# Deeper weight staging in the output-mixing phase, with a signature tidy-up in the spectrum phase

A Trainium2 kernel in raw Bass, reviewed for correctness before it was run.

## The reference

~~~python
import math
import jax, jax.numpy as jnp
from jax import lax
import numpy as np
D_MODEL = 1024
BATCH = 1
SEQ = 256
DEPTH = 1
DEC_BATCH = 1
DEC_SEQ = 2048
PAST_LEN = 128
ATT_HEADS = 8
KV_HEADS = 2
HEAD_DIM = 64
GQA_GROUP = ATT_HEADS // KV_HEADS
ATT_W = ATT_HEADS * HEAD_DIM
WINDOW = 128
BLOCK = 128
N_BUCKETS = 32
MAX_DIST = 128
HY_CH = D_MODEL - ATT_W
SHORT_K = 3
FILTER_HIDDEN = 64
N_BANDS = 16
POS_DIM = 1 + 2 * N_BANDS
FAST_DECAY_PCT = 0.3
SLOW_DECAY_PCT = 1.5
DECAY_TARGET = 1e-2
IN_W = 3 * HY_CH + (ATT_HEADS + 2 * KV_HEADS) * HEAD_DIM
D_FF = -(-8 * D_MODEL // (3 * 256)) * 256
EPS = 1e-6
kernel_name = "hymba_style_hyena_window_gqa_encoder"
def rms_norm(x, g):
    xf = x.astype(jnp.float32)
    y = xf * lax.rsqrt(jnp.mean(xf * xf, axis=-1, keepdims=True) + EPS)
    return (y * g.astype(jnp.float32)).astype(x.dtype)
def short_conv(u, w, b):
    up = jnp.pad(u, ((0, 0), (1, 1), (0, 0)))
    return up[:, :-2] * w[0] + up[:, 1:-1] * w[1] + up[:, 2:] * w[2] + b
def implicit_filter(L, f_w1, f_b1, f_freq, f_w2, f_b2, f_w3):
    f32 = jnp.float32
    t_idx = jnp.arange(L, dtype=f32)[:, None]
    t_norm = t_idx / max(L - 1, 1)
    bands = jnp.linspace(1e-4, N_BANDS - 1, N_BANDS, dtype=f32)
    w = (2.0 * math.pi) * t_idx * bands[None, :] / L
    z = jnp.concatenate([t_norm, jnp.cos(w), -jnp.sin(w)], axis=-1)
    freq = f_freq.astype(f32)
    h = jnp.sin(freq * (z @ f_w1.astype(f32) + f_b1.astype(f32)))
    h = jnp.sin(freq * (h @ f_w2.astype(f32) + f_b2.astype(f32)))
    h = h @ f_w3.astype(f32)
    min_decay = math.log(DECAY_TARGET) / FAST_DECAY_PCT
    max_decay = math.log(DECAY_TARGET) / SLOW_DECAY_PCT
    deltas = jnp.linspace(min_decay, max_decay, HY_CH, dtype=f32)
    decay = jnp.exp(-t_norm * jnp.abs(deltas)[None, :])
    h = h.reshape(L, 2, HY_CH) * decay[:, None, :]
    return h[:, 0], h[:, 1]
def bidir_long_conv(u, h_f, h_b, d_skip):
    B, L, C = u.shape
    uf = u.astype(jnp.float32)
    k = jnp.concatenate([h_f, jnp.zeros((1, C), jnp.float32), h_b[:0:-1]], axis=0)
    U = jnp.fft.rfft(uf, n=2 * L, axis=1)
    K = jnp.fft.rfft(k, axis=0)
    y = jnp.fft.irfft(U * K[None], n=2 * L, axis=1)[:, :L]
    return y + uf * d_skip.astype(jnp.float32)
def hyena_mixer(u, conv_w, conv_b, f_w1, f_b1, f_freq, f_w2, f_b2, f_w3, hy_skip):
    L = u.shape[1]
    uc = short_conv(u, conv_w, conv_b)
    x0, x1, v = jnp.split(uc, 3, axis=-1)
    h_f, h_b = implicit_filter(L, f_w1, f_b1, f_freq, f_w2, f_b2, f_w3)
    y = bidir_long_conv(x1 * v, h_f, h_b, hy_skip)
    return (x0.astype(jnp.float32) * y).astype(u.dtype)
def t5_bucket(rel):
    nb2 = N_BUCKETS // 2
    max_exact = nb2 // 2
    ret = jnp.where(rel > 0, nb2, 0)
    n = jnp.abs(rel)
    large = max_exact + (jnp.log(jnp.maximum(n, 1).astype(jnp.float32) / max_exact)
                         / math.log(MAX_DIST / max_exact) * (nb2 - max_exact)).astype(jnp.int32)
    large = jnp.minimum(large, nb2 - 1)
    return ret + jnp.where(n < max_exact, n, large)
def band_bias_and_mask(L, rel_bias):
    nb = L // BLOCK
    i = jnp.arange(BLOCK)[:, None]
    j = jnp.arange(3 * BLOCK)[None, :]
    rel = j - BLOCK - i
    bias = rel_bias.astype(jnp.float32)[t5_bucket(rel)]
    bias = bias.transpose(2, 0, 1).reshape(KV_HEADS, GQA_GROUP, BLOCK, 3 * BLOCK)
    kpos = jnp.arange(nb)[:, None, None] * BLOCK + j[None] - BLOCK
    mask = (jnp.abs(rel) <= WINDOW)[None] & (kpos >= 0) & (kpos < L)
    return bias, mask
def to_band(t, L):
    B, _, H, D = t.shape
    nb = L // BLOCK
    tp = jnp.pad(t, ((0, 0), (BLOCK, BLOCK), (0, 0), (0, 0)))
    return jnp.concatenate(
        [tp[:, s * BLOCK: s * BLOCK + L].reshape(B, nb, BLOCK, H, D) for s in range(3)], axis=2)
def window_gqa(q, k, v, q_gain, k_gain, sink, rel_bias):
    B, L = q.shape[0], q.shape[1]
    nb = L // BLOCK
    q = rms_norm(q.reshape(B, L, ATT_HEADS, HEAD_DIM), q_gain).astype(jnp.float32)
    k = rms_norm(k.reshape(B, L, KV_HEADS, HEAD_DIM), k_gain).astype(jnp.float32)
    v = v.reshape(B, L, KV_HEADS, HEAD_DIM).astype(jnp.float32)
    qb = q.reshape(B, nb, BLOCK, KV_HEADS, GQA_GROUP, HEAD_DIM)
    kb = to_band(k, L)
    vb = to_band(v, L)
    bias, mask = band_bias_and_mask(L, rel_bias)
    s = jnp.einsum('bnqhgd,bnkhd->bnhgqk', qb, kb) * (HEAD_DIM ** -0.5) + bias
    s = jnp.where(mask[None, :, None, None], s, -jnp.inf)
    sk = sink.astype(jnp.float32).reshape(KV_HEADS, GQA_GROUP)[None, None, :, :, None]
    m = jnp.maximum(jnp.max(s, axis=-1), sk)
    p = jnp.exp(s - m[..., None])
    denom = jnp.sum(p, axis=-1) + jnp.exp(sk - m)
    o = jnp.einsum('bnhgqk,bnkhd->bnqhgd', p, vb) / jnp.moveaxis(denom, -1, 2)[..., None]
    return o.reshape(B, L, ATT_W)
def encoder_layer(x, norm1, w_in, conv_w, conv_b, f_w1, f_b1, f_freq, f_w2, f_b2, f_w3,
                  hy_skip, q_gain, k_gain, sink, rel_bias, hy_gain, at_gain, w_out,
                  norm2, w_gate_up, w_down):
    xn = rms_norm(x, norm1)
    proj = xn @ w_in
    hy_in = proj[..., :3 * HY_CH]
    o = 3 * HY_CH
    q = proj[..., o:o + ATT_W]
    k = proj[..., o + ATT_W:o + ATT_W + KV_HEADS * HEAD_DIM]
    v = proj[..., o + ATT_W + KV_HEADS * HEAD_DIM:]
    y_hy = hyena_mixer(hy_in, conv_w, conv_b, f_w1, f_b1, f_freq, f_w2, f_b2, f_w3, hy_skip)
    y_at = window_gqa(q, k, v, q_gain, k_gain, sink, rel_bias).astype(x.dtype)
    mixed = jnp.concatenate([rms_norm(y_hy, hy_gain), rms_norm(y_at, at_gain)], axis=-1)
    h = x + mixed @ w_out
    gu = rms_norm(h, norm2) @ w_gate_up
    gate, up = jnp.split(gu, 2, axis=-1)
    return h + (jax.nn.silu(gate) * up) @ w_down
def setup_inputs(seed: int = 0) -> dict:
    key = jax.random.key(seed)
    ks = jax.random.split(key, 24)
    nrm = lambda k, shape, s: jax.random.normal(k, shape, jnp.float32) * s
    return {
        "x_prompt": nrm(ks[0], (BATCH, SEQ, D_MODEL), 1.0),
        "x_sample": nrm(ks[1], (DEC_BATCH, DEC_SEQ, D_MODEL), 1.0),
        "norm1": 1.0 + nrm(ks[2], (DEPTH, D_MODEL), 0.02),
        "w_in": nrm(ks[3], (DEPTH, D_MODEL, IN_W), D_MODEL ** -0.5),
        "conv_w": nrm(ks[4], (DEPTH, SHORT_K, 3 * HY_CH), SHORT_K ** -0.5),
        "conv_b": nrm(ks[5], (DEPTH, 3 * HY_CH), 0.02),
        "f_w1": nrm(ks[6], (DEPTH, POS_DIM, FILTER_HIDDEN), POS_DIM ** -0.5),
        "f_b1": nrm(ks[7], (DEPTH, FILTER_HIDDEN), 0.02),
        "f_freq": 1.0 + nrm(ks[8], (DEPTH, FILTER_HIDDEN), 0.02),
        "f_w2": nrm(ks[9], (DEPTH, FILTER_HIDDEN, FILTER_HIDDEN), FILTER_HIDDEN ** -0.5),
        "f_b2": nrm(ks[10], (DEPTH, FILTER_HIDDEN), 0.02),
        "f_w3": nrm(ks[11], (DEPTH, FILTER_HIDDEN, 2 * HY_CH), FILTER_HIDDEN ** -0.5),
        "hy_skip": nrm(ks[12], (DEPTH, HY_CH), 1.0),
        "q_gain": 1.0 + nrm(ks[13], (DEPTH, HEAD_DIM), 0.02),
        "k_gain": 1.0 + nrm(ks[14], (DEPTH, HEAD_DIM), 0.02),
        "sink": nrm(ks[15], (DEPTH, ATT_HEADS), 0.5),
        "rel_bias": nrm(ks[16], (N_BUCKETS, ATT_HEADS), 0.5),
        "hy_gain": 1.0 + nrm(ks[17], (DEPTH, HY_CH), 0.02),
        "at_gain": 1.0 + nrm(ks[18], (DEPTH, ATT_W), 0.02),
        "w_out": nrm(ks[19], (DEPTH, D_MODEL, D_MODEL), D_MODEL ** -0.5),
        "norm2": 1.0 + nrm(ks[20], (DEPTH, D_MODEL), 0.02),
        "w_gate_up": nrm(ks[21], (DEPTH, D_MODEL, 2 * D_FF), D_MODEL ** -0.5),
        "w_down": nrm(ks[22], (DEPTH, D_FF, D_MODEL), D_FF ** -0.5),
    }
def reference(x_prompt, x_sample, norm1, w_in, conv_w, conv_b, f_w1, f_b1, f_freq, f_w2,
              f_b2, f_w3, hy_skip, q_gain, k_gain, sink, rel_bias, hy_gain, at_gain, w_out,
              norm2, w_gate_up, w_down):
    y_prompt = x_prompt
    y_sample = x_sample
    for l in range(DEPTH):
        layer_args = (norm1[l], w_in[l], conv_w[l], conv_b[l], f_w1[l], f_b1[l], f_freq[l],
                      f_w2[l], f_b2[l], f_w3[l], hy_skip[l], q_gain[l], k_gain[l], sink[l],
                      rel_bias, hy_gain[l], at_gain[l], w_out[l], norm2[l], w_gate_up[l],
                      w_down[l])
        y_prompt = encoder_layer(y_prompt, *layer_args)
        y_sample = encoder_layer(y_sample, *layer_args)
    return (y_prompt, y_sample)
_drawn_inputs = setup_inputs
def setup_inputs(seed=0):
    import zlib
    import numpy as np
    out = dict(_drawn_inputs(seed))
    spreads = {}
    factors = {'conv_b': 3.008,
     'f_b1': 3.137,
     'f_freq': 5.406,
     'f_b2': 2.736,
     'q_gain': 5.386,
     'k_gain': 5.625,
     'sink': 8.0,
     'hy_gain': 5.013,
     'at_gain': 5.449,
     'norm2': 5.226}
    for name, (base, spread) in spreads.items():
        noise = np.random.default_rng([zlib.crc32(name.encode()), seed]).standard_normal(out[name].shape)
        drawn = base * np.exp(spread * noise) if base else spread * noise
        out[name] = __import__('jax').numpy.asarray(drawn.astype(out[name].dtype))
    for name, factor in factors.items():
        out[name] = (out[name] * factor).astype(out[name].dtype)
    return out
~~~

## The kernel before

This version passed the check below.

Parts that the change does not touch are left out, as marked.

~~~python
from contextlib import ExitStack
import concourse.bass as bass
from concourse import mybir
P = 128
D = 1024
KT = D // P
LS, LP = 2048, 256
T = LS + LP
NTT = T // P
CH = 384
NCH = T // CH
HY = 512
CT = HY // P
HEADS, KVH, HD = 8, 2, 64
FF = 2816
FT = FF // P
N1, N2 = 128, 16
NOCT = P // 8
EPS = 1e-6
NEG = -1e30
TWO_PI_HI = 6.28125
TWO_PI_LO = 0.0019353071795864769
ROUNDER = 12582912.0
F32 = mybir.dt.float32
F32R = mybir.dt.float32r
ACT = mybir.ActivationFunctionType
ALU = mybir.AluOpType
AX_X = mybir.AxisListType.X
ds = bass.ds
def scratch(nc, name, shape):
    return nc.dram_tensor(name, shape, F32, kind="Internal").ap()
class Room:
# ... lines 33 to 35 left out
    def sb(self, name, shape, dt=F32):
        return self.ctx.enter_context(self.nc.sbuf_tensor(f"{self.tag}_{name}", shape, dt))
    def ps(self, name, shape):
        return self.ctx.enter_context(self.nc.psum_tensor(f"{self.tag}_{name}", shape, F32))
    def sem(self, name):
        self.own.append(self.ctx.enter_context(self.nc.semaphore(f"{self.tag}_{name}")))
# ... lines 42 to 44 left out
    def dma_sem(self, name):
        return self.nc.alloc_semaphore(f"{self.tag}_{name}")
# ... lines 47 to 326 left out
def project(nc, x, w_in, norm1, conv, gains, block_ones, ident_in, u_dram, x0_dram, qk_dram, v_dram):
    with ExitStack() as ctx:
# ... lines 329 to 365 left out
        TPC = CH // P
        HU = 3 * CT
        with nc.Block() as block:
# ... lines 369 to 542 left out
            def _(dve):
# ... lines 544 to 574 left out
                for n in range(HU):
# ... lines 576 to 582 left out
                    for k, (a, b) in enumerate(((0, 0), (2304, 2), (256, 0), (2306, 2))):
                        o = slice(0, LS) if b == 0 else slice(LS, T)
                        size = LS if b == 0 else LP
                        if k >= 2:
                            dve.wait_ge(tapped, 4 * n + k - 1)
                        dve.scalar_tensor_tensor(c[:, o], row[:, a:a + size], w[:, 0:1] if k < 2 else w[:, 2:3], c[:, o], ALU.mult, ALU.add).then_inc(tapped, 1)
                    if typ == 1:
                        dve.wait_ge(tapped, 4 * n + 4)
                        dve.tensor_tensor(c1[:], c1[:], c2[:], ALU.mult).then_inc(gated, 1)
                for m in range(5 * NCH):
                    n = HU + m // NCH
# ... lines 594 to 600 left out
                    g = gq[:, 0:1] if m < 4 * NCH else gq[:, 1:2]
                    dve.scalar_tensor_tensor(oc[:, m % 2, :], qc[:, m % 4, :], g, rt[:, m % 2, :], ALU.mult, ALU.mult).then_inc(normed, 1)
        r.clear()
def u_rows(nc, u_dram, x0_dram, skip, ident_in, fwd, p_fwd, p_inv, kp_dram, a_dram, yt):
    with ExitStack() as ctx:
        r = Room(nc, ctx, "ur")
        NG = 3
        GT = NTT // NG
# ... lines 609 to 634 left out
        with nc.Block() as block:
# ... lines 636 to 656 left out
            def _(pool):
# ... lines 658 to 664 left out
                def step(t, s, b):
                    bring(t + 2, s)
                    pool.wait_ge(spectral, 2 * t + 2)
                    pool.dma_start(table[:, s].rearrange("p a b -> p (a b)"), tile(fwd, t + 2)).then_inc(table_in[s], 16)
                pool.wait_ge(u_in[0], 16)
# ... lines 670 to 681 left out
            def _(pe):
# ... lines 683 to 689 left out
                def step(t, s, b):
# ... lines 691 to 693 left out
                    for c in range(2):
                        at_least(pe, (copied_a, copied_v)[c], t - 1)
                        o = slice(c * P, (c + 1) * P)
                        triple(pe, spec[:, s, c, :], (table[:, s, 0, o], table[:, s, 1, o]), (uhi[:, s], ulo[:, s]), True, True).then_inc(spectral, 1)
                turn_tile(0, 0, 0)
                paired(pe, N2, step)
# ... lines 700 to 702 left out
                for k in range(2):
                    for c in range(2):
                        pe.wait_ge((copied_a, copied_v)[c], N2 - 1 + k)
                        for n in range(2):
                            o = slice(c * LP + k * P, c * LP + (k + 1) * P)
                            last = triple(pe, spec[:, k, c, :], (ptable[:, n, 0, o], ptable[:, n, 1, o]), (uhi[:, n], ulo[:, n]), n == 0, n == 1)
                        last.then_inc(spectral, 1)
                pe.wait_ge(y_low, 1)
                for k in range(CT):
                    o = slice(k * P, (k + 1) * P)
                    for i in range(4):
                        last = triple(pe, back[:, k, :], (yhi[:, i // 2, i % 2, o], ylo[:, i // 2, i % 2, o]),
                                      (pinv[:, i // 2, i % 2, 0], pinv[:, i // 2, i % 2, 1]), i == 0, i == 3)
                last.then_inc(returned, 1)
            @block.scalar
            def _(act):
# ... lines 719 to 722 left out
                def step(t, s, b):
                    high(t + 1, 1 - s)
                    at_least(act, stored[s], 16 * b)
                    act.wait_ge(spectral, 2 * t + 1)
                    act.copy(out[:, s, 0:HY], spec[:, s, 0, :]).then_inc(copied_a, 1)
                high(0, 0)
                paired(act, N2, step)
                high(N2 + 1, 1)
                act.wait_ge(product, 4)
                act.copy(yhi[:], yf[:]).then_inc(y_high, 1)
            @block.vector
            def _(dve):
                def low(t, s):
                    dve.wait_ge(u_high, t + 1)
                    dve.tensor_tensor(ulo[:, s], turn[:, s, :], uhi[:, s].bitcast(F32), ALU.subtract).then_inc(u_low, 1)
                def step(t, s, b):
                    low(t + 1, 1 - s)
                    at_least(dve, stored[s], 16 * b)
                    dve.wait_ge(spectral, 2 * t + 2)
                    dve.tensor_copy(out[:, s, HY:2 * HY], spec[:, s, 1, :]).then_inc(copied_v, 1)
                low(0, 0)
                paired(dve, N2, step)
                low(N2 + 1, 1)
                dve.wait_ge(consts, 16 * 4)
                dve.wait_ge(spectral, 2 * N2 + 4)
                for k in range(2):
                    for c, dst in enumerate((pa, pb)):
                        by = kp[:, k, c:c + 1, :].to_broadcast([P, 2, HY])
                        last = dve.tensor_tensor(dst[:, k], spec[:, k], by, ALU.mult)
                        last.then_inc(product, 1) if k and c else None
                dve.wait_ge(product, 1)
                dve.tensor_tensor(yf[:, :, 0, :], pa[:, :, 0, :], pb[:, :, 1, :], ALU.subtract).then_inc(product, 1)
                dve.tensor_tensor(yf[:, :, 1, :], pa[:, :, 1, :], pb[:, :, 0, :], ALU.add).then_inc(product, 1)
                dve.tensor_tensor(up[:], u[:, :, LS:T], sk[:].rearrange("p (k o) -> p k o", o=1).to_broadcast([P, CT, LP]), ALU.mult).then_inc(product, 1)
                dve.wait_ge(y_high, 1)
                dve.tensor_tensor(ylo[:], yf[:], yhi[:].bitcast(F32), ALU.subtract).then_inc(y_low, 1)
                dve.wait_ge(product, 4)
                dve.wait_ge(returned, 1)
                dve.tensor_tensor(up[:], up[:], back[:], ALU.add).then_inc(gated, 1)
                dve.wait_ge(gated, 1)
                dve.tensor_tensor(yt[:, 0:CT, LS:T], up[:], x0p[:], ALU.mult).then_inc(gated, 1)
        r.clear()
def spectrum_product(nc, dft16, a_dram, k_dram, z_dram):
    with ExitStack() as ctx:
# ... lines 767 to 777 left out
        out = r.sb("out", [P, 2, 2 * HY])
        spec = r.ps("spec", [P, 2, 2, 512])
        back = r.ps("back", [P, 2, 2, 512])
        tables, a_in, k_in, stored = r.dma_sem("tables"), r.sems("a_in", 2), r.sems("k_in", 2), r.dma_sems("stored", 2)
        a_high, a_low, spectral, product, summed = (r.sem(n) for n in ("a_high", "a_low", "spectral", "product", "summed"))
        y_high, y_low, returned, copied = (r.sem(n) for n in ("y_high", "y_low", "returned", "copied"))
        with nc.Block() as block:
            @block.sync
            def _(sp):
                def load(t, s, b):
                    at_least(sp, a_low, t - 1)
                    sp.dma_start(a[:, s].rearrange("p q c -> p (q c)"), a_dram[:, ds(t * 8, 8), :]).then_inc(a_in[s], 16)
                    at_least(sp, product, 2 * t - 2)
                    sp.dma_start(k[:, s].rearrange("p q c -> p (q c)"), tile(k_dram, t)).then_inc(k_in[s], 16)
                paired(sp, NOCT, load)
            @block.gpsimd
            def _(pool):
                pool.dma_start(g[:], dft16).then_inc(tables, 16)
                def add(t, s):
                    pool.wait_ge(product, 2 * t + 2)
                    at_least(pool, y_low, t - 1)
                    pool.tensor_tensor(yf[:, s, 0, :], pa[:, s, 0, :], pb[:, s, 1, :], ALU.subtract).then_inc(summed, 1)
                    pool.tensor_tensor(yf[:, s, 1, :], pa[:, s, 1, :], pb[:, s, 0, :], ALU.add).then_inc(summed, 1)
                def store(t, s):
                    pool.wait_ge(copied, 2 * t + 2)
                    pool.dma_start(tile(z_dram, t), out[:, s, :]).then_inc(stored[s], 16)
                def step(t, s, b):
                    add(t + 2, s)
                    store(t, s)
                add(0, 0)
                add(1, 1)
                paired(pool, NOCT - 2, step)
                store(NOCT - 2, 0)
                store(NOCT - 1, 1)
                for s in range(2):
                    pool.wait_ge(stored[s], 8 * NOCT)
            @block.tensor
            def _(pe):
                pe.wait_ge(tables, 16)
                def parts(t, out_bank, x, signs, done, sem):
                    for c in range(2):
                        for n, (m, q) in enumerate(signs[c]):
                            last = triple(pe, out_bank[:, c, :], (g[:, m, 0], g[:, m, 1]), (x[0][:, q], x[1][:, q]), n == 0, n == 1)
                        last.then_inc(sem, 1)
                def forward(t, s):
                    pe.wait_ge(a_low, t + 1)
                    at_least(pe, product, 2 * t - 2)
                    parts(t, spec[:, s], (ahi[:, s], alo[:, s]), (((0, 0), (2, 1)), ((1, 0), (0, 1))), None, spectral)
                def inverse(t, s):
                    pe.wait_ge(y_low, t + 1)
                    at_least(pe, copied, 2 * t - 2)
                    parts(t, back[:, s], (yhi[:, s], ylo[:, s]), (((0, 0), (1, 1)), ((2, 0), (0, 1))), None, returned)
                def step(t, s, b):
                    forward(t + 2, s)
                    inverse(t, s)
                forward(0, 0)
                forward(1, 1)
                paired(pe, NOCT - 2, step)
                inverse(NOCT - 2, 0)
                inverse(NOCT - 1, 1)
            @block.scalar
            def _(act):
                def a_part(t, s, b):
                    act.wait_ge(a_in[s], 16 * b + 16)
                    at_least(act, spectral, 2 * t - 2)
                    act.copy(ahi[:, s], a[:, s]).then_inc(a_high, 1)
                def y_part(t, s):
                    act.wait_ge(summed, 2 * t + 2)
                    at_least(act, returned, 2 * t - 2)
                    act.copy(yhi[:, s], yf[:, s]).then_inc(y_high, 1)
                def copy_out(t, s, b):
                    at_least(act, stored[s], 16 * b)
                    for c in range(2):
                        act.wait_ge(returned, 2 * t + c + 1)
                        act.copy(out[:, s, c * HY:(c + 1) * HY], back[:, s, c, :]).then_inc(copied, 1)
                def step(t, s, b, ahead=3):
                    if ahead >= 3:
                        a_part(t + 3, 1 - s, b + 1 + s)
                    if ahead >= 1:
                        y_part(t + 1, 1 - s)
                    copy_out(t, s, b)
                a_part(0, 0, 0)
                a_part(1, 1, 0)
                a_part(2, 0, 1)
                y_part(0, 0)
                paired(act, NOCT - 4, step)
                for t in range(NOCT - 4, NOCT):
                    step(t, t % 2, t // 2, NOCT - 1 - t)
            @block.vector
            def _(dve):
                def a_part(t, s):
                    dve.wait_ge(a_high, t + 1)
                    dve.tensor_tensor(alo[:, s], a[:, s], ahi[:, s].bitcast(F32), ALU.subtract).then_inc(a_low, 1)
                def multiply(t, s, b):
                    dve.wait_ge(spectral, 2 * t + 2)
                    dve.wait_ge(k_in[s], 16 * b + 16)
                    at_least(dve, summed, 2 * t - 2)
                    for c, dst in enumerate((pa, pb)):
                        by = k[:, s, c:c + 1, :].to_broadcast([P, 2, HY])
                        dve.tensor_tensor(dst[:, s], spec[:, s], by, ALU.mult).then_inc(product, 1)
                def y_part(t, s):
                    dve.wait_ge(y_high, t + 1)
                    dve.tensor_tensor(ylo[:, s], yf[:, s], yhi[:, s].bitcast(F32), ALU.subtract).then_inc(y_low, 1)
                def step(t, s, b, ahead=3):
                    if ahead >= 3:
# ... lines 883 to 896 left out
def inverse_rows(nc, inv, z_dram, x0_dram, skip, ident_in, yt):
    with ExitStack() as ctx:
# ... lines 899 to 914 left out
        with nc.Block() as block:
# ... lines 916 to 928 left out
            def _(pool):
                pool.wait_ge(consts, 32)
                def step(t, s, b):
                    at_least(pool, summed, t - 1)
                    pool.dma_start(table[:, s].rearrange("p a b c -> p (a b c)"), tile(inv, t)).then_inc(table_in[s], 16)
                    at_least(pool, added, t - 1)
                    pool.tensor_tensor(us[:, s], yt[:, CT:2 * CT, ds(t * P, P)], sk[:].rearrange("p (k o) -> p k o", o=1).to_broadcast([P, CT, P]), ALU.mult).then_inc(skipped, 1)
                paired(pool, N2, step)
            @block.tensor
            def _(pe):
# ... lines 939 to 945 left out
                def turn(t, s):
                    pe.wait_ge(rows_out, t + 1)
                    at_least(pe, added, t - 1)
                    for k in range(CT):
                        last = pe.transpose(back[:, s, k, :], rows[:, s, k * P:(k + 1) * P], ident[:])
                    last.then_inc(returned, 1)
                def step(t, s, b):
                    multiply(t + 1, 1 - s, b + s)
# ... lines 954 to 978 left out
            def _(dve):
                def low(t, s):
                    dve.wait_ge(z_high, t + 1)
                    dve.tensor_tensor(zlo[:, s], z[:, s], zhi[:, s].bitcast(F32), ALU.subtract).then_inc(z_low, 1)
                def finish(t, s, b):
                    dve.wait_ge(x0_in[s], 16 * b + 16)
                    dve.wait_ge(returned, t + 1)
                    dve.wait_ge(skipped, t + 1)
                    dve.tensor_tensor(ys[:, s], us[:, s], back[:, s], ALU.add).then_inc(added, 1)
                    dve.wait_ge(added, t + 1)
                    dve.tensor_tensor(yt[:, 0:CT, ds(t, N1, N2)], ys[:, s], x0[:, :, ds(t * P, P)], ALU.mult).then_inc(gated, 1)
                def step(t, s, b):
                    low(t + 2, s)
# ... lines 992 to 998 left out
def bias_rows(nc, rel_bias, onehot, flip, ident_in, qk_dram, v_dram, r_dram, bias, ks2, vs2):
    with ExitStack() as ctx:
# ... lines 1001 to 1014 left out
        NV = (NTT + 3) // 4
        with nc.Block() as block:
# ... lines 1017 to 1056 left out
            def _(dve):
# ... lines 1058 to 1060 left out
                for i in range(NV):
                    n = min(4, NTT - 4 * i)
                    dve.wait_ge(v_high, i + 1)
                    dve.tensor_tensor(vs2[:, 1, 4 * i:4 * i + n, :], turn[:, i % 2, 0:n * P].rearrange("p (t c) -> p t c", t=n),
                                      vs2[:, 0, 4 * i:4 * i + n, :].bitcast(F32), ALU.subtract).then_inc(v_low, 1)
                dve.wait_ge(k_high, 1)
                dve.tensor_tensor(ks2[:, 1, :], k[:], ks2[:, 0, :].bitcast(F32), ALU.subtract).then_inc(k_low, 1)
# ... lines 1068 to 1071 left out
def attend(nc, sink, ident_in, qk_dram, bias, ks2, vs2, yt):
    NS = LS // P
# ... lines 1074 to 1085 left out
    with ExitStack() as ctx:
# ... lines 1087 to 1108 left out
        def run(engine, step, first):
# ... lines 1110 to 1115 left out
            for n in range(NS - 2, NTT):
                step(n, n % 2, n // 2)
        def is_last(n, back=0):
            return isinstance(n, int) and n >= NTT - 1 - back
        def is_first(n):
            return isinstance(n, int) and n == 0
        with nc.Block() as block:
# ... lines 1123 to 1137 left out
            def _(pool):
# ... lines 1139 to 1142 left out
                def bring_v(n, s, free):
                    k0, nk, _ = ends(n)
                    at_least(pool, weighted, free)
                    pool.dma_start(vs[:, s, :, 0:nk, :], vs2[:, :, ds(k0, nk), :]).then_inc(v_in[s], 16)
                def scale(n, s, half):
                    nk = ends(n)[1]
                    h = slice(4 * half, 4 * half + 4)
                    pool.wait_ge(inverted, 2 * n + half + 1)
                    rd = stat[:, s, 5, h].rearrange("p (h o) -> p h o", o=1).to_broadcast([P, 4, P])
                    for kb in range(nk):
                        part = prob[:, s, h, kb * P:(kb + 1) * P]
                        pool.tensor_tensor(part, part, rd, ALU.mult).then_inc(scaled, 1)
                def first():
                    bring_k(0, 0)
# ... lines 1157 to 1219 left out
            def _(act):
# ... lines 1221 to 1257 left out
                def out_half(n, half, units):
                    rows = slice(64 * half, 64 * half + 64)
                    act.wait_ge(weighted, units)
                    cols = ds(n * P, P)
                    act.copy(yt[rows, CT:2 * CT, cols], acc[rows, half, :].rearrange("p (j c) -> p j c", j=4)).then_inc(done, 1)
                run(act, step, first)
            @block.vector
            def _(dve):
                dve.wait_ge(consts, 32)
                def q_part(n, s):
                    dve.wait_ge(q_high, n + 1)
                    dve.tensor_tensor(qlo[:, s], q[:, s], qhi[:, s].bitcast(F32), ALU.subtract).then_inc(q_low, 1)
                def bias_head(n, s, h):
                    _, nk, o = ends(n)
# ... lines 1272 to 1275 left out
                    dve.wait_ge(biased, 8 * n + h + 1)
                    dve.tensor_scalar(stat[:, s, 1, h:h + 1], stat[:, s, 0, h:h + 1], sk[:, h:h + 1], -1.0, ALU.max, ALU.mult).then_inc(negated, 1)
                    if h % 4 == 3:
                        a = slice(h - 3, h + 1)
                        dve.wait_ge(negated, 8 * n + h + 1)
                        dve.tensor_tensor(stat[:, s, 3, a], sk[:, a], stat[:, s, 1, a], ALU.add).then_inc(shifted, 1)
                def denominators(n, s, half):
                    a = slice(4 * half, 4 * half + 4)
                    dve.wait_ge(sunk, 2 * n + half + 1)
                    dve.wait_ge(raised, 8 * n + 4 * half + 4)
                    dve.tensor_tensor(stat[:, s, 4, a], stat[:, s, 2, a], stat[:, s, 3, a], ALU.add).then_inc(totalled, 1)
                    dve.wait_ge(totalled, 2 * n + half + 1)
                    dve.reciprocal(stat[:, s, 5, a], stat[:, s, 4, a]).then_inc(inverted, 1)
                def first():
                    q_part(0, 0)
                    q_part(1, 1)
                    for h in range(HEADS):
                        bias_head(0, 0, h)
                    for half in range(2):
                        denominators(0, 0, half)
                def step(n, s, m):
                    nk = ends(n)[1]
                    for i in range(2 * nk):
                        if i == 1 and not is_first(n):
                            denominators(n, s, 1)
                        if i == nk + 1 and not is_last(n):
                            denominators(n + 1, 1 - s, 0)
                        dve.wait_ge(p_high, units_before(n) + i + 1)
                        dve.tensor_tensor(plo[:, i % 2, :], turn[:, i % 2, :], phi[:, i % 2, :].bitcast(F32), ALU.subtract).then_inc(p_low, 1)
                        if not is_last(n):
                            for h in heads_after(i, nk):
                                bias_head(n + 1, 1 - s, h)
                        if i == 2 and not is_last(n, 1):
                            q_part(n + 2, s)
                run(dve, step, first)
        r.clear()
def mix_out(nc, x, w_hy, w_at, hy_gain, at_gain, h_dram, yt):
    with ExitStack() as ctx:
        r = Room(nc, ctx, "mo")
        raw = r.sb("raw", [P, 2, D])
        whi = r.sb("whi", [P, KT, D], F32R)
        wlo = r.sb("wlo", [P, KT, D], F32R)
        gain = r.sb("gain", [P, KT])
        ones = r.sb("ones", [P, 2])
        x_in = r.sb("x_in", [P, 2, D])
        h = r.sb("h", [P, 2, D])
        yhi = r.sb("yhi", [P, 2, KT, P], F32R)
        ylo = r.sb("ylo", [P, 2, KT, P], F32R)
        sq = r.sb("sq", [P, 2, KT, P])
        sq4 = r.sb("sq4", [P, 2, 2, P])
        stat = r.sb("stat", [P, 2, 4])
        acc = r.ps("acc", [P, 2, 2, 512])
        sums = r.ps("sums", [P, 2, 512])
        consts, set_up, w_in, w_high, w_low = r.sem("consts"), r.sem("set_up"), r.sems("w_in", 2), r.sem("w_high"), r.sem("w_low")
        xs_in, stored = r.sems("xs_in", 2), r.dma_sems("stored", 2)
        y_high, y_low, squared, summed, rooted, inverted = (r.sem(n) for n in ("y_high", "y_low", "squared", "summed", "rooted", "inverted"))
        gathered, mixed, first_added, added = r.sem("gathered"), r.sem("mixed"), r.sem("first_added"), r.sem("added")
        with nc.Block() as block:
            @block.sync
            def _(sp):
                for i, g in enumerate((hy_gain, at_gain)):
                    sp.dma_start(gain[:, 4 * i:4 * i + 4], g).then_inc(consts, 16)
                for k in range(KT):
                    if k >= 2:
                        sp.wait_ge(w_low, k - 1)
                    sp.dma_start(raw[:, k % 2, :], (w_hy if k < CT else w_at)[:, k % CT, :]).then_inc(w_in[k % 2], 16)
                def load(t, s, b):
                    at_least(sp, added, 2 * t - 2)
                    sp.dma_start(x_in[:, s, :], tile(x, t)).then_inc(xs_in[s], 16)
                paired(sp, NTT, load)
            @block.gpsimd
            def _(pool):
                def store(t, s, b):
                    pool.wait_ge(added, 2 * t + 2)
                    pool.dma_start(tile(h_dram, t), h[:, s, :]).then_inc(stored[s], 16)
                paired(pool, NTT, store)
                for s in range(2):
                    pool.wait_ge(stored[s], 8 * NTT)
            @block.tensor
            def _(pe):
                pe.wait_ge(set_up, 2)
                def step(t, s, b):
                    pe.wait_ge(gathered, t + 1)
                    at_least(pe, rooted, t - 1)
                    for m in range(2):
                        last = pe.matmul(sums[:, s, m:m + 1], sq4[:, s, m, :], ones[:, 0:1], start=True, stop=True)
                    last.then_inc(summed, 1)
                    pe.wait_ge(y_low, t + 1)
                    for half in range(2):
                        at_least(pe, added, 2 * t - 1 + half)
                        for m in range(2):
                            for k in range(CT * m, CT * m + CT):
                                o = slice(512 * half, 512 * half + 512)
                                if isinstance(t, int) and t == 0 and half == 0:
                                    pe.wait_ge(w_low, k + 1)
                                last = triple(pe, acc[:, half, m, :], (yhi[:, s, k, :], ylo[:, s, k, :]), (whi[:, k, o], wlo[:, k, o]), k == CT * m, k == CT * m + CT - 1)
                        last.then_inc(mixed, 1)
                paired(pe, NTT, step)
            @block.scalar
            def _(act):
                act.wait_ge(consts, 32)
                def y_part(t, s):
                    cols = yt[:, :, ds(t * P, P)]
                    at_least(act, mixed, 2 * t - 2)
                    at_least(act, gathered, t - 1)
                    act.copy(yhi[:, s], cols).then_inc(y_high, 1)
                    act.activation(sq[:, s], cols, ACT.Square).then_inc(squared, 1)
                y_part(0, 0)
                for k in range(KT):
                    act.wait_ge(w_in[k % 2], 16 * (k // 2 + 1))
                    act.activation(whi[:, k, :], raw[:, k % 2, :], ACT.Identity, scale=gain[:, k:k + 1]).then_inc(w_high, 1)
                act.wait_ge(set_up, 2)
                def step(t, s, b, more=True):
                    act.wait_ge(summed, t + 1)
                    at_least(act, added, 2 * t - 2)
                    act.activation(stat[:, s, 0:2], sums[:, s, 0:2], ACT.Sqrt, scale=1.0 / HY, bias=ones[:, 1:2]).then_inc(rooted, 1)
                    if more:
                        y_part(t + 1, 1 - s)
                paired(act, NTT - 2, step)
                step(NTT - 2, 0, 0)
                step(NTT - 1, 1, 0, False)
            @block.vector
            def _(dve):
                dve.memset(ones[:, 0:1], 1.0).then_inc(set_up, 1)
                dve.memset(ones[:, 1:2], EPS).then_inc(set_up, 1)
                def y_part(t, s):
                    dve.wait_ge(y_high, t + 1)
                    dve.tensor_tensor(ylo[:, s], yt[:, :, ds(t * P, P)], yhi[:, s].bitcast(F32), ALU.subtract).then_inc(y_low, 1)
                    dve.wait_ge(squared, t + 1)
                    at_least(dve, summed, t - 1)
                    dve.tensor_reduce(sq4[:, s], sq[:, s].rearrange("p (m k) c -> p m c k", m=2), AX_X, ALU.add).then_inc(gathered, 1)
                y_part(0, 0)
                dve.wait_ge(consts, 32)
                for k in range(KT):
                    dve.wait_ge(w_high, k + 1)
                    dve.scalar_tensor_tensor(wlo[:, k, :], raw[:, k % 2, :], gain[:, k:k + 1], whi[:, k, :].bitcast(F32), ALU.mult, ALU.subtract).then_inc(w_low, 1)
                def step(t, s, b, more=True):
                    if more:
                        y_part(t + 1, 1 - s)
                    dve.wait_ge(rooted, t + 1)
                    dve.reciprocal(stat[:, s, 2:4], stat[:, s, 0:2]).then_inc(inverted, 1)
                    dve.wait_ge(inverted, t + 1)
                    dve.wait_ge(xs_in[s], 16 * b + 16)
                    at_least(dve, stored[s], 16 * b)
                    for half in range(2):
                        o = slice(512 * half, 512 * half + 512)
                        dve.wait_ge(mixed, 2 * t + half + 1)
                        dve.scalar_tensor_tensor(h[:, s, o], acc[:, half, 0, :], stat[:, s, 2:3], x_in[:, s, o], ALU.mult, ALU.add).then_inc(first_added, 1)
                        dve.wait_ge(first_added, 2 * t + half + 1)
                        dve.scalar_tensor_tensor(h[:, s, o], acc[:, half, 1, :], stat[:, s, 3:4], h[:, s, o], ALU.mult, ALU.add).then_inc(added, 1)
                paired(dve, NTT - 2, step)
                step(NTT - 2, 0, NTT // 2 - 1)
                step(NTT - 1, 1, NTT // 2 - 1, False)
        r.clear()
def feed_forward(nc, h_dram, norm2, w_gate_up, w_down, ident_in, y):
    G, GT = 3, NTT // 3
    GC = GT * P
    NC = FT // 2
    NV = 2 * GT
    with ExitStack() as ctx:
        r = Room(nc, ctx, "ff")
        ident = r.sb("ident", [P, P])
        gbc = r.sb("gbc", [P, D])
        eps = r.sb("eps", [P, 1])
        xhi = r.sb("xhi", [P, KT, GC], F32R)
        xlo = r.sb("xlo", [P, KT, GC], F32R)
        h = r.sb("h", [P, GT, D])
        raw = r.sb("raw", [P, 2, 2, KT, P])
        whi = r.sb("whi", [P, 2, 2, KT, P], F32R)
        wlo = r.sb("wlo", [P, 2, 2, KT, P], F32R)
        draw = r.sb("draw", [P, 2, D])
        dhi = r.sb("dhi", [P, 2, D], F32R)
        dlo = r.sb("dlo", [P, 2, D], F32R)
        ahi = r.sb("ahi", [P, 2, 2, GC], F32R)
        alo = r.sb("alo", [P, 2, 2, GC], F32R)
# ... lines 1451 to 1481 left out
        with nc.Block() as block:
            @block.sync
            def _(sp):
                sp.dma_start(ident[:], ident_in).then_inc(consts, 16)
                sp.dma_start(gbc[:], norm2.partition_broadcast(P)).then_inc(consts, 16)
                def load_tile(f, p, n):
                    gate, up = (f * P, f * P + FF) if isinstance(f, int) else (sp.snap(f * P), sp.snap(f * P + FF))
                    sp.wait_ge(w_low, W0 + n - 1)
                    sp.dma_start(raw[:, p, 0], w_gate_up[:, :, ds(gate, P)]).then_inc(gate_in[p], 16)
                    sp.dma_start(raw[:, p, 1], w_gate_up[:, :, ds(up, P)]).then_inc(gate_in[p], 16)
                def load_down(c, n):
                    row = c * 2 if isinstance(c, int) else sp.snap(c * 2)
# ... lines 1494 to 1522 left out
            def _(pe):
# ... lines 1524 to 1545 left out
                def tile_half(f, p, t):
                    if t == 0:
                        pe.wait_ge(w_low, W0 + f + 1)
                    pe.wait_ge(gated, GA0 + 2 * f + t - 1)
                    for m in range(2):
# ... lines 1551 to 1572 left out
            def _(act):
                act.wait_ge(set_up, 1)
                def tile_high(f, p, half):
                    act.wait_ge(gate_in[p], 32 * half + 32)
                    act.wait_ge(hidden, H0 + 2 * f - 2)
                    act.copy(whi[:, p], raw[:, p]).then_inc(w_high, 1)
                tile_high(0, 0, 0)
                def tokens(g):
                    for j in range(GT + 1):
                        n = GT * g + j
                        if j < GT:
# ... lines 1584 to 1586 left out
                            act.wait_ge(squared, n + 1)
                            act.activation(stat[:, j % 2, 1:2], stat[:, j % 2, 0:1], ACT.Sqrt, scale=1.0 / D, bias=eps[:]).then_inc(rooted, 1)
                        if j:
                            for q in range(2):
                                act.wait_ge(turned, T0 + 2 * n - 1 + q)
                                act.copy(xhi[:, 4 * q:4 * q + 4, (j - 1) * P:j * P], down[:, (2 * j - 2 + q) % 4, :].rearrange("p (k c) -> p k c", k=4)).then_inc(x_high, 1)
                def tile_step(g, c, par, p):
# ... lines 1594 to 1599 left out
                    for t in range(2):
# ... lines 1601 to 1603 left out
                        act.wait_ge(lowered, L0 + NV * c - NV)
                        act.copy(ahi[:, par, p, t * CH:(t + 1) * CH], prod[:, t, :]).then_inc(a_high, 1)
                groups(act, tokens, tile_step, lambda g, c, par: None, lambda g, c: tokens(g + 1))
            @block.vector
            def _(dve):
                dve.nop().then_inc(w_low, W0)
                dve.nop().then_inc(d_low, D0)
                dve.nop().then_inc(gated, GA0)
                dve.nop().then_inc(added, A0)
                dve.memset(eps[:], EPS).then_inc(set_up, 1)
                def tile_low(f, p):
                    dve.wait_ge(w_high, f + 1)
                    dve.tensor_tensor(wlo[:, p], raw[:, p], whi[:, p].bitcast(F32), ALU.subtract).then_inc(w_low, 1)
                tile_low(0, 0)
                dve.wait_ge(consts, 32)
                def norm(g, j):
# ... lines 1620 to 1622 left out
                    dve.wait_ge(inverted, n + 1)
                    dve.scalar_tensor_tensor(xs[:, j % 2, :], h[:, j, :], stat[:, j % 2, 2:3], gbc[:], ALU.mult, ALU.mult).then_inc(scaled, 1)
                def tokens(g, normed=0):
                    for j in range(GT + 1):
# ... lines 1627 to 1629 left out
                        if j:
                            for q in range(2):
                                o = (slice(None), slice(4 * q, 4 * q + 4), slice((j - 1) * P, j * P))
                                dve.wait_ge(x_high, 2 * n - 1 + q)
                                dve.tensor_tensor(xlo[o], down[:, (2 * j - 2 + q) % 4, :].rearrange("p (k c) -> p k c", k=4), xhi[o].bitcast(F32), ALU.subtract).then_inc(x_low, 1)
                def tile_step(g, c, par, p):
                    f = 2 * c + p
                    if p:
                        dve.wait_ge(d_high, c + 1)
                        dve.tensor_tensor(dlo[:], draw[:], dhi[:].bitcast(F32), ALU.subtract).then_inc(d_low, 1)
                    tile_low(f + 1, 1 - p)
                    for t in range(2):
                        dve.wait_ge(bent, 2 * f + t + 1)
                        dve.tensor_tensor(prod[:, t, :], silu[:, t, :], acc[:, t, 1, 0:CH], ALU.mult).then_inc(gated, 1)
                        dve.wait_ge(a_high, 2 * f + t + 1)
                        o = slice(t * CH, (t + 1) * CH)
                        dve.tensor_tensor(alo[:, par, p, o], prod[:, t, :], ahi[:, par, p, o].bitcast(F32), ALU.subtract).then_inc(a_low, 1)
                def chunk_step(g, c, par, turn_over=False):
                    for v in range(NV):
# ... lines 1649 to 1658 left out
def build(nc, given, y):
# ... lines 1660 to 1670 left out
    with ExitStack() as ctx:
        yt = ctx.enter_context(nc.sbuf_tensor("yt", [P, KT, T], F32))
# ... lines 1673 to 1737 left out
def kernel(**inputs):
# ... lines 1739 to 1744 left out
    laid = {
        "x": np.concatenate([a["x_sample"][0], a["x_prompt"][0]], axis=0),
        "w_in": a["w_in"][0], "norm1": a["norm1"][0], "conv": conv,
        "gains": np.stack([np.tile(a["q_gain"][0], 2), np.tile(a["k_gain"][0], 2)], axis=1),
# ... lines 1749 to 1759 left out
    given = {k: nc.dram_tensor(k, v.shape, F32, kind="ExternalInput").ap() for k, v in arrays.items()}
    y = nc.dram_tensor("y", (T, D), F32, kind="ExternalOutput").ap()
# ... lines 1762 to 1765 left out
~~~

## The change

The mixing phase loads eight weight row-blocks, scales them by their gains and splits each into high and low parts before the token loop. The staging buffer `raw` grows from two slots to four, with one arrival semaphore per slot, so that the sync queue can issue four loads before it must wait for a slot. The scalar and vector engines follow the same slot numbering. In the spectrum phase the helper `parts` loses two parameters that it never used.

~~~diff
--- before.py
+++ after.py
@@ -813,21 +813,21 @@
                     pool.wait_ge(stored[s], 8 * NOCT)
             @block.tensor
             def _(pe):
                 pe.wait_ge(tables, 16)
-                def parts(t, out_bank, x, signs, done, sem):
+                def parts(out_bank, x, signs, sem):
                     for c in range(2):
                         for n, (m, q) in enumerate(signs[c]):
                             last = triple(pe, out_bank[:, c, :], (g[:, m, 0], g[:, m, 1]), (x[0][:, q], x[1][:, q]), n == 0, n == 1)
                         last.then_inc(sem, 1)
                 def forward(t, s):
                     pe.wait_ge(a_low, t + 1)
                     at_least(pe, product, 2 * t - 2)
-                    parts(t, spec[:, s], (ahi[:, s], alo[:, s]), (((0, 0), (2, 1)), ((1, 0), (0, 1))), None, spectral)
+                    parts(spec[:, s], (ahi[:, s], alo[:, s]), (((0, 0), (2, 1)), ((1, 0), (0, 1))), spectral)
                 def inverse(t, s):
                     pe.wait_ge(y_low, t + 1)
                     at_least(pe, copied, 2 * t - 2)
-                    parts(t, back[:, s], (yhi[:, s], ylo[:, s]), (((0, 0), (1, 1)), ((2, 0), (0, 1))), None, returned)
+                    parts(back[:, s], (yhi[:, s], ylo[:, s]), (((0, 0), (1, 1)), ((2, 0), (0, 1))), returned)
                 def step(t, s, b):
                     forward(t + 2, s)
                     inverse(t, s)
                 forward(0, 0)
@@ -1311,9 +1311,9 @@
         r.clear()
 def mix_out(nc, x, w_hy, w_at, hy_gain, at_gain, h_dram, yt):
     with ExitStack() as ctx:
         r = Room(nc, ctx, "mo")
-        raw = r.sb("raw", [P, 2, D])
+        raw = r.sb("raw", [P, 4, D])
         whi = r.sb("whi", [P, KT, D], F32R)
         wlo = r.sb("wlo", [P, KT, D], F32R)
         gain = r.sb("gain", [P, KT])
         ones = r.sb("ones", [P, 2])
@@ -1325,9 +1325,9 @@
         sq4 = r.sb("sq4", [P, 2, 2, P])
         stat = r.sb("stat", [P, 2, 4])
         acc = r.ps("acc", [P, 2, 2, 512])
         sums = r.ps("sums", [P, 2, 512])
-        consts, set_up, w_in, w_high, w_low = r.sem("consts"), r.sem("set_up"), r.sems("w_in", 2), r.sem("w_high"), r.sem("w_low")
+        consts, set_up, w_in, w_high, w_low = r.sem("consts"), r.sem("set_up"), r.sems("w_in", 4), r.sem("w_high"), r.sem("w_low")
         xs_in, stored = r.sems("xs_in", 2), r.dma_sems("stored", 2)
         y_high, y_low, squared, summed, rooted, inverted = (r.sem(n) for n in ("y_high", "y_low", "squared", "summed", "rooted", "inverted"))
         gathered, mixed, first_added, added = r.sem("gathered"), r.sem("mixed"), r.sem("first_added"), r.sem("added")
         with nc.Block() as block:
@@ -1335,11 +1335,11 @@
             def _(sp):
                 for i, g in enumerate((hy_gain, at_gain)):
                     sp.dma_start(gain[:, 4 * i:4 * i + 4], g).then_inc(consts, 16)
                 for k in range(KT):
-                    if k >= 2:
-                        sp.wait_ge(w_low, k - 1)
-                    sp.dma_start(raw[:, k % 2, :], (w_hy if k < CT else w_at)[:, k % CT, :]).then_inc(w_in[k % 2], 16)
+                    if k >= 4:
+                        sp.wait_ge(w_low, k - 3)
+                    sp.dma_start(raw[:, k % 4, :], (w_hy if k < CT else w_at)[:, k % CT, :]).then_inc(w_in[k % 4], 16)
                 def load(t, s, b):
                     at_least(sp, added, 2 * t - 2)
                     sp.dma_start(x_in[:, s, :], tile(x, t)).then_inc(xs_in[s], 16)
                 paired(sp, NTT, load)
@@ -1381,10 +1381,10 @@
                     act.copy(yhi[:, s], cols).then_inc(y_high, 1)
                     act.activation(sq[:, s], cols, ACT.Square).then_inc(squared, 1)
                 y_part(0, 0)
                 for k in range(KT):
-                    act.wait_ge(w_in[k % 2], 16 * (k // 2 + 1))
-                    act.activation(whi[:, k, :], raw[:, k % 2, :], ACT.Identity, scale=gain[:, k:k + 1]).then_inc(w_high, 1)
+                    act.wait_ge(w_in[k % 4], 16 * (k // 4 + 1))
+                    act.activation(whi[:, k, :], raw[:, k % 4, :], ACT.Identity, scale=gain[:, k:k + 1]).then_inc(w_high, 1)
                 act.wait_ge(set_up, 2)
                 def step(t, s, b, more=True):
                     act.wait_ge(summed, t + 1)
                     at_least(act, added, 2 * t - 2)
@@ -1407,9 +1407,9 @@
                 y_part(0, 0)
                 dve.wait_ge(consts, 32)
                 for k in range(KT):
                     dve.wait_ge(w_high, k + 1)
-                    dve.scalar_tensor_tensor(wlo[:, k, :], raw[:, k % 2, :], gain[:, k:k + 1], whi[:, k, :].bitcast(F32), ALU.mult, ALU.subtract).then_inc(w_low, 1)
+                    dve.scalar_tensor_tensor(wlo[:, k, :], raw[:, k % 4, :], gain[:, k:k + 1], whi[:, k, :].bitcast(F32), ALU.mult, ALU.subtract).then_inc(w_low, 1)
                 def step(t, s, b, more=True):
                     if more:
                         y_part(t + 1, 1 - s)
                     dve.wait_ge(rooted, t + 1)
~~~

## The check

The check is the build for the chip, then a run in the instruction-level simulator with its race detector on. The run must end, and the outputs must be finite and agree with the reference within bounds. The ways it can end:

A. it passes
B. a data race: two accesses to the same memory (SBUF, PSUM or DRAM) that nothing orders, a PSUM bank conflict among them
C. a semaphore race: a wait that different increments can meet, or an increment or clear that is not ordered with a wait and can change what the wait sees
D. deadlock or hang: instructions wait on each other for ever, whether the build finds the cycle, the simulator stops, or the run times out
E. NaN or inf turns up in an output or on the way
F. wrong values: finite, but they differ from the reference by more than the check allows
G. a read of memory that was never written or still holds another tile's data, or an access out of bounds
H. the build refuses the kernel: no space, an operand or instruction that the hardware rules do not allow, or a check of the builder such as low-precision accumulation
I. the chip stops the program with an error

## The review, before the run

**Slot reuse in `raw` (highest risk).** Slot `k % 4` is written by the sync DMA. It is read by ScalarE (`act.activation(whi[:, k, :], raw[:, k % 4, :], ...)`) and by VectorE (`dve.scalar_tensor_tensor(wlo[:, k, :], raw[:, k % 4, :], ...)`).
- Loads 0 to 3 go to four distinct slots with no wait.
- Load k = 4..7 waits `sp.wait_ge(w_low, k - 3)`, which is 1, 2, 3, 4. `w_low` reaches k-3 when VectorE has finished block k-4, the last user of that slot.
- VectorE starts that block only after `dve.wait_ge(w_high, k + 1)`, so ScalarE's read of the slot is ordered before the overwrite too. The distance 4 matches the slot count.

**Arrival counts.** `w_in[k % 4]` receives exactly two increments of 16, from blocks j and j+4.
- ScalarE waits `16 * (k // 4 + 1)`: 16 for k = 0..3 and 32 for k = 4..7.
- The second DMA on a semaphore is issued only after `w_low` has passed block j, hence after ScalarE's wait for 16. No two DMAs in flight share one semaphore, so completions cannot mix.
- VectorE does not wait on `w_in`. It is covered through `w_high`, as before.

**All users changed together.** The tensor shape, the semaphore count, the load, the ScalarE read and the VectorE read all use 4. No `% 2` for `raw` remains. The `s` indices on `x_in`, `h`, `yhi`, `sq` and `stat` are separate two-slot rings and are untouched.

**Deadlock.** Sync issues the gains and four blocks, then needs `w_low >= 1`. ScalarE needs `consts` and `w_in[0]`. VectorE runs `y_part(0, 0)` from ScalarE's `y_high` and `squared`, then needs `consts` and `w_high`. None of these waits on sync's later loads. PE waits on `w_low` up to 8, and eight increments are made. The `x_in` loads still follow the weights on the queue and nothing earlier needs them.

**Space.** Bytes per partition in this phase:
- `raw` is 4·1024·4 = 16384, up from 8192.
- `whi` and `wlo` take 65536.
- `x_in` and `h` take 16384.
- `yhi` and `ylo` take 16384.
- `sq` takes 8192 and `sq4` takes 2048.
- The small tensors take about 72.

The sum is 125000. `yt` adds 8·2304·4 = 73728, giving 198728. The Trainium skill's SBUF page gives about 208 KiB (212992) usable on trn2, so about 14 KB remains.

The hidden part of `build` could keep `bias`, `ks2` and `vs2` live here. From their use they come to roughly 48 KB together. The old version at 190536 would then not have fitted either, so they are presumably released before this phase. A leftover of 14 to 22 KB would break only the new version. That, or a tighter builder limit, is the one place that cannot be closed from the visible lines.

**Semaphore budget.** Two more make 24 in this phase, including the two `stored` ones, against 256 on the core. The new ones come from `r.sems`, the same path as before, so `r.clear()` covers them.

**PSUM.** `acc` takes four banks and `sums` two. Neither is touched.

**`parts` in the spectrum phase.** The old `t` and `done` were never read in the body. The new order is `(out_bank, x, signs, sem)`. Both calls pass bank, operand pair, sign table and `spectral` or `returned`, in that order. These are the only two calls in the tensor block. The matmul order, start and stop flags and increments are unchanged.

**Numerics and initialisation.** The same blocks meet the same gains (`gain[:, k:k + 1]`). Every slot is written before it is read. The high/low arithmetic is unchanged.

**Least trusted place:** the SBUF total in the mixing phase, because other live allocations are hidden.

A 93%, B 1.5%, C 1%, D 0.5%, E 0.3%, F 0.7%, G 0.5%, H 2.3%, I 0.2%
Forecast: A

## The result

The version passed the check.

## Which parts matter

Each of these was run through the same check:

- the change without its part at lines 1329 to 1329 (from `consts, set_up, w_in, w_high, w_low = r.sem("consts"), r.sem("set_up")`) of the kernel before: was refused by the build ("IndexError: list index out of range /   line 1762, in kernel: build(nc, given, y) /   line 1683, in build: mix_out(nc, x, g["w_out_hy"], g["w_out_at"], g["hy_gain"], g["at_gain"], h_dram, yt)")
- the change without its part at lines 1339 to 1341 (from `if k >= 2:`) of the kernel before: deadlocked ("DeadlockException: Deadlock detected! / simulate(): machine quiescent with 55 timeline(s) still parked — deadlock: /   core 0 I-8118: parked on SemWait { wait: SyncWait { sync_type: semaphore, id: 113, ant_name: Some("mo_w_low"), wait_mode: sem_ge_imm, wait_value: Some(3), wait_reg: None }, receive_overhead_ns: 0 }")
- the change without its part at lines 1385 to 1411 (from `act.wait_ge(w_in[k % 2], 16 * (k // 2 + 1))`) of the kernel before: deadlocked ("DeadlockException: Deadlock detected! / simulate(): machine quiescent with 51 timeline(s) still parked — deadlock: /   core 0 I-12805: parked on SemWait { wait: SyncWait { sync_type: semaphore, id: 130, ant_name: Some("mo_added"), wait_mode: sem_ge_reg, wait_value: None, wait_reg: Some("SP_tmp_8134") }, receive_overhead_ns: 0 }")

## Why

The change moves one staging ring from two slots to four, in five places: the shape of `raw`, the number of `w_in` semaphores, the load, the ScalarE read and the VectorE read. All five moved, and the full version passed.

**Slot reuse.** Loads 0 to 3 go to slots 0 to 3 with no wait. Load k = 4..7 passes `sp.wait_ge(w_low, k - 3)`, that is 1 to 4, so VectorE has finished block k-4, the last user of slot `k % 4`. VectorE began that block only after `dve.wait_ge(w_high, k + 1)`, so ScalarE's read of the slot is over as well. A wait one lower (`k - 4`) would let load 4 overwrite slot 0 while VectorE could still be reading block 0; this was not run.

**Arrival counts.** Each `w_in` semaphore receives 16 from block j and 16 from block j+4. ScalarE waits `16 * (k // 4 + 1)`, so 16 and then 32. The second load on a semaphore is issued after the first block is used, so two loads in flight never share one. With only two semaphores indexed by `k % 2`, blocks 0 and 2 could be in flight together and a wait for 16 could be met by a mixture. That form was not run.

**Runs with a part left out.** These show that the semaphore count, the load loop and the pair of reads (left out as one part) must move together; no run leaves out the shape of `raw`.
- With two semaphores and `k % 4` indices, the build stops with "IndexError: list index out of range" inside `mix_out`.
- With the old load loop, sync increments only `w_in[0]` and `w_in[1]`. ScalarE passes k = 0 and 1 and waits at k = 2 on `w_in[2]`, which nothing increments. VectorE then waits for `w_high` 3, and `w_low` stays at 2. Sync at k = 4 waits `w_low` for k - 1 = 3, and the tensor engine at its k = 2 waits for 3 too. The message shows `mo_w_low` with value 3, which fits either waiter; the printed line names no engine.
- With the old ScalarE and VectorE indices, ScalarE at k = 2 waits for `w_in[0]` at 32. Load 4 supplies it, so slot 0 by then holds block 4 in place of block 2. At k = 4 it waits for 48, but each semaphore ends at 32. `w_low` stops at 4, which is enough for sync to issue loads 6 and 7 and move on to `x_in`. It then parks on `mo_added`, whose increments come only after the weights are complete. The parked wait in the message is far from the root. The wrong weights never reach a comparison.

**Space.** `raw` grows by 8192 bytes per partition. The build of the full version accepted it, which settles that it fits. The margin left, and which other tensors are live here, are not shown.

**The `parts` signature.** The body never read `t` or `done`, and both calls give bank, operand pair, sign table and semaphore in the new order. No run leaves this part out; the pass covers it only as part of the whole. The runs also do not show whether four staged loads are any faster.

## On a chip

The pass leaves open how four outstanding loads behave in time on a chip, and whether they save any. The Trainium skill's page "DMA: Bandwidth & Descriptors" says DMAs in flight on one queue need not finish in order and asks for one semaphore per slot in flight, which the `w_in[k % 4]` indexing follows. No chip run is shown.

## The review in hindsight

The review was right. Two steps decided it: matching the wait `k - 3` to a reuse distance of four, and counting two increments of 16 on each `w_in` against waits of 16 and 32. Its remark that the semaphore count, the load and both reads all use 4 is the point that the partial reverts bear out, since each mixed version that was run failed to build or deadlocked.

One count was wrong. It put the semaphores of this phase at 24. The lines give 8 (`consts`, `set_up`, four `w_in`, `w_high`, `w_low`), 2 `xs_in`, 2 `stored`, 6 from `y_high` to `inverted`, and 4 from `gathered` to `added`: 22, up from 20. Against 256 this changed nothing.

Its largest doubt, the SBUF total, could not be closed from the visible lines; the build closed it. The sum of 125000 bytes for the phase, plus 73728 for `yt`, is correct.

## What to carry to other kernels

When a ring changes depth, list every place that holds the depth: buffer shape, semaphore count, writer's slot and reuse wait, and each reader's slot and arrival count. Then count increments against waits per semaphore to the end of the loop; here the two partial reverts that built deadlocked. In such a deadlock, trace back from the reported wait, since the printed waiter may be stuck on a semaphore far downstream of the unmet count.
